# A change to a kernel

A Trainium2 kernel in raw Bass. Each change is traced through the code before it is run; then its result is given, and at the end why.

## The inputs

From the reference program:

~~~python
D_MODEL = 1024
BATCH = 1
SEQ = 1024
DEPTH = 2
DEC_BATCH = 8
DEC_SEQ = 4
PAST_LEN = 4096
PAGE_SIZE = 128
N_MIXERS = 2
N_ATTN_LAYERS = (DEPTH + 1) // 2
N_SSM_LAYERS = DEPTH // 2
N_HEADS = 8
Q_LORA = 384
KV_LORA = 256
QK_NOPE = 64
QK_ROPE = 32
QK_HEAD = QK_NOPE + QK_ROPE
V_HEAD = 64
ROPE_THETA = 10000.0
Q_BLOCK = 128
D_SSM = D_MODEL
SSM_GROUP = 16
N_GROUPS = D_SSM // SSM_GROUP
SSM_STATE = 64
DT_MIN = 0.001
DT_MAX = 0.1
D_FF = 2816
CONV_W = 3
NORM_EPS = 1e-6
kernel_name = 'mla_s5_convffn_hybrid_step'
~~~

The reference program's inputs, by name, type and shape:

~~~text
x_prompt: float32 [1, 1024, 1024]
x_sample: float32 [8, 4, 1024]
cache_ckv: float32 [1, 320, 128, 256]
cache_kpe: float32 [1, 320, 128, 32]
state_ssm_re: float32 [1, 8, 64, 64]
state_ssm_im: float32 [1, 8, 64, 64]
state_conv: float32 [2, 8, 2, 5632]
page_table: int32 [8, 32]
attn_norm: float32 [1, 1024]
attn_w_in: float32 [1, 1024, 672]
attn_q_lat_norm: float32 [1, 384]
attn_w_q_up: float32 [1, 384, 768]
attn_kv_lat_norm: float32 [1, 256]
attn_w_kv_up: float32 [1, 256, 1024]
attn_q_norm: float32 [1, 96]
attn_k_norm: float32 [1, 96]
attn_w_out: float32 [1, 512, 1024]
ssm_norm: float32 [1, 1024]
ssm_w_in: float32 [1, 1024, 1024]
ssm_log_dt: float32 [1, 64, 64]
ssm_a_re: float32 [1, 64, 64]
ssm_a_im: float32 [1, 64, 64]
ssm_b_re: float32 [1, 64, 64, 16]
ssm_b_im: float32 [1, 64, 64, 16]
ssm_c_re: float32 [1, 64, 16, 64]
ssm_c_im: float32 [1, 64, 16, 64]
ssm_d: float32 [1, 1024]
ssm_w_out: float32 [1, 1024, 2048]
ffn_norm: float32 [2, 1024]
ffn_w_up: float32 [2, 1024, 5632]
ffn_conv_w: float32 [2, 3, 5632]
ffn_conv_b: float32 [2, 5632]
ffn_w_down: float32 [2, 2816, 1024]
~~~

## The kernel

This version passes the check below. Parts that the changes do not touch are left out, as marked.

~~~python
import itertools
import math
from contextlib import ExitStack
import numpy as np
import concourse.bass as bass
from concourse import mybir
F32 = mybir.dt.float32
F32R = mybir.dt.float32r
I32 = mybir.dt.int32
ACT = mybir.ActivationFunctionType
ALU = mybir.AluOpType
AXX = mybir.AxisListType.X
P = 128
DM, KT = 1024, 8
TP, NSEQ, NDEC = 1024, 8, 4
TS = NSEQ * NDEC
T = TP + TS
# ... lines 18 to 20 left out
H, QL, KVL, NOPE, ROPE, VH = 8, 384, 256, 64, 32, 64
QKH = NOPE + ROPE
PROJ = QL + KVL + ROPE
SCALE = float(QKH) ** -0.5
# ... lines 25 to 27 left out
NB = TP // P + 1
def rows_of(b):
    return TS if isinstance(b, int) and b == NB - 1 else P
def staged(eng, step, first, last, total):
    for i in range(first):
        step(i)
    with eng.Fori(first, last) as i:
        step(i)
    for i in range(last, total):
        step(i)
def in_range(i, lag, n):
    return not isinstance(i, int) or 0 <= i - lag < n
def wait_at_least(eng, sem, value):
    if not isinstance(value, int) or value > 0:
        eng.wait_ge(sem, value)
def project(nc, io, resid, consts, keep):
    ident = consts["ident"]
    qT, kT, v_all, qT_s, kT_s, c_new = (keep[n] for n in ("qT", "kT", "v_all", "qT_s", "kT_s", "c_new"))
    with ExitStack() as ctx:
        def sb(name, shape, dt=F32):
            return ctx.enter_context(nc.sbuf_tensor("pj_" + name, shape, dt))
        def ps(name, shape):
            return ctx.enter_context(nc.psum_tensor("pj_" + name, shape, F32))
        def sem(name):
            return ctx.enter_context(nc.semaphore("pj_" + name))
        w_in = sb("w_in", [P, KT, PROJ])
        w_q = sb("w_q", [P, QL // P, H * QKH])
        w_kv = keep["w_kv"]
        g_x = sb("g_x", [P, KT])
        g_q = sb("g_q", [P, QL // P])
        g_kv = sb("g_kv", [P, KVL])
        g_qk = sb("g_qk", [QKH, 3])
        rope = sb("rope", [P, NB, 2, ROPE])
        xb = sb("xb", [P, DM])
        junk = sb("junk", [P, 2 * H * QKH])
        junk_x = keep["o_all"][:, 0:2, :].rearrange("p a n -> p (a n)")
        stat = sb("stat", [P, 16])
        stat_qk = sb("stat_qk", [P, 3, 2 * H])
        xT = keep["raw"][:, :].rearrange("p (k n) -> p k n", k=KT)
        proj = sb("proj", [P, PROJ])
# ... lines 68 to 73 stand in the diff
        turn = ps("turn", [P, 8, P])
        pj = ps("pj", [P, 2, 512])
        pq = ps("pq", [P, 2, 512])
        pkv = ps("pkv", [P, 2, 512])
        s5_in = sem("s5_in")
        wts_in = sem("wts_in")
        w_in_in = [sem(f"w_in_in{i}") for i in range(4)]
        g_x_in = sem("g_x_in")
        wq_in = sem("wq_in")
        wkv_in = sem("wkv_in")
        wq_scaled = sem("wq_scaled")
        x_in = sem("x_in")
        w_scaled = sem("w_scaled")
# ... lines 87 to 92 left out
        x_stored = sem("x_stored")
        pj_done = sem("pj_done")
        pj_kept = sem("pj_kept")
        l_sq = sem("l_sq")
        l_ms = sem("l_ms")
        l_sd = sem("l_sd")
        l_done = sem("l_done")
        l_out = sem("l_out")
# ... lines 101 to 106 stand in the diff
        qk_full = sem("qk_full")
        h_sq = sem("h_sq")
        h_ms = sem("h_ms")
        h_sd = sem("h_sd")
        h_done = sem("h_done")
        q_turned = sem("q_turned")
        q_kept = sem("q_kept")
        k_turned = sem("k_turned")
# ... lines 115 to 120 stand in the diff
        @block.sync
        def _(sp):
            def load_x(b):
                n = rows_of(b)
                wait_at_least(sp, x_sq, b)
                wait_at_least(sp, x_turned, b)
                src = io["x_sample"] if n == TS else io["x_prompt"][bass.ds(b * P, P), :]
# ... lines 128 to 132 left out
            for part in range(4):
                k = slice(2 * part, 2 * part + 2)
                sp.dma_start(w_in[:, k, :], w_src[:, k, :]).then_inc(w_in_in[part], 16)
# ... lines 136 to 143 left out
            sp.dma_start(w_kv[:, :, :], io["attn_w_kv_up"][0].rearrange("(k p) n -> p k n", p=P)).then_inc(wkv_in, 16)
            def step(i):
                if in_range(i, -1, NB) and not (isinstance(i, int) and i == 0):
                    load_x(i + 1)
                n = rows_of(i)
                sp.wait_ge(l_done, i + 1)
                if n == TS:
                    dst_c, dst_r = io["new_ckv_sample"], io["new_kpe_sample"]
                else:
# ... lines 153 to 164 stand in the diff
        def _(pool):
            def step(b):
                n = rows_of(b)
                pool.wait_ge(x_kept, b + 1)
                nc.gpsimd.tensor_copy(resid[:, :, cols(b)], xT[:, :, 0:n]).then_inc(x_stored, 1)
            step(0)
            pool.wait_ge(wts_in, 16 * 5)
            pool.wait_ge(wq_in, 16)
            for k in range(QL // P):
                nc.gpsimd.tensor_scalar(w_q[:, k, :], w_q[:, k, :], g_q[:, k:k + 1], None, ALU.mult).then_inc(wq_scaled, 1)
            nc.gpsimd.tensor_tensor(g_qk[:, 2:3], g_qk[:, 0:1], g_qk[:, 1:2], ALU.mult).then_inc(wq_scaled, 1)
            with nc.gpsimd.Fori(1, NB - 1) as b:
                step(b)
            step(NB - 1)
        @block.tensor
        def _(pe):
            def turn_x(b):
                n = rows_of(b)
                pe.wait_ge(x_in, (b + 1) * 16)
                wait_at_least(pe, l_kept, b - 1)
                wait_at_least(pe, k_kept, b - 2)
# ... lines 186 to 202 stand in the diff
                pe.wait_ge(l_done, b + 1)
                pe.wait_ge(x_kept, b + 1 + later)
                wait_at_least(pe, k_kept, b - 1)
                for k in range(5):
                    mm = nc.tensor.transpose(turn[:, k, 0:n], lat[0:n, k * P:(k + 1) * P], ident[0:n, 0:n])
                mm.then_inc(l_turned, 1)
            def queries(b):
                n = rows_of(b)
# ... lines 211 to 273 stand in the diff
                n = rows_of(b)
                act.wait_ge(x_in, (b + 1) * 16)
                wait_at_least(act, x_ms, b)
                nc.scalar.activation(junk_x[0:n, :], xb[0:n, :], ACT.Square, accum_out=stat[0:n, 0:1]).then_inc(x_sq, 1)
            def keep_xT(b):
                n = rows_of(b)
                act.wait_ge(x_turned, b + 1)
                wait_at_least(act, pj_done, b)
                wait_at_least(act, x_stored, b)
                nc.scalar.activation(xT[:, :, 0:n], turn[:, :, 0:n], ACT.Copy).then_inc(x_kept, 1)
            def block_root(b):
                n = rows_of(b)
                act.wait_ge(x_ms, b + 1)
                nc.scalar.activation(stat[0:n, 2:3], stat[0:n, 1:2], ACT.Sqrt).then_inc(x_sd, 1)
            def keep_latT(b):
                n = rows_of(b)
                act.wait_ge(l_turned, b + 1)
                wait_at_least(act, kv_done, b)
                nc.scalar.activation(latT[:, :, 0:n], turn[:, 0:5, 0:n], ACT.Copy).then_inc(l_kept, 1)
            def keep_proj(b):
                n = rows_of(b)
                act.wait_ge(pj_done, b + 1)
                act.wait_ge(x_rs, b + 1)
                wait_at_least(act, l_done, b)
                nc.scalar.activation(proj[0:n, :].rearrange("p (a n) -> p a n", a=2), pj[0:n, :, 0:PROJ // 2],
                                     ACT.Copy, scale=stat[0:n, 3:4]).then_inc(pj_kept, 1)
            def latent_squares(b):
                n = rows_of(b)
                act.wait_ge(pj_kept, b + 1)
                wait_at_least(act, l_ms, b)
                nc.scalar.activation(junk[0:n, 0:QL], proj[0:n, 0:QL], ACT.Square, scale=float(QL) ** -0.5,
                                     accum_out=stat[0:n, 4:5])
                nc.scalar.activation(junk[0:n, QL:QL + KVL], proj[0:n, QL:QL + KVL], ACT.Square, scale=float(KVL) ** -0.5,
                                     accum_out=stat[0:n, 5:6]).then_inc(l_sq, 1)
                act.wait_ge(l_ms, b + 1)
                nc.scalar.activation(stat[0:n, 8:10], stat[0:n, 6:8], ACT.Sqrt).then_inc(l_sd, 1)
            def keep_qT(b):
                n = rows_of(b)
# ... lines 312 to 336 stand in the diff
                nc.scalar.activation(stat_qk[0:n, 1, :], stat_qk[0:n, 0, :], ACT.Sqrt).then_inc(h_sd, 1)
# ... lines 338 to 367 stand in the diff
            def scale_rows():
                for k in range(KT):
                    if k % 2 == 0:
                        dve.wait_ge(w_in_in[k // 2], 16)
                    nc.vector.tensor_scalar(w_in[:, k, :], w_in[:, k, :], g_x[:, k:k + 1], None, ALU.mult).then_inc(w_scaled, 1)
            def block_scale(b):
                n = rows_of(b)
# ... lines 375 to 377 left out
            def block_inverse(b):
                n = rows_of(b)
                dve.wait_ge(x_sd, b + 1)
                wait_at_least(dve, pj_kept, b)
                nc.vector.reciprocal(stat[0:n, 3:4], stat[0:n, 2:3]).then_inc(x_rs, 1)
            def norm_latents(b):
                n = rows_of(b)
# ... lines 385 to 391 left out
                nc.vector.tensor_scalar(lat[0:n, 0:QL], proj[0:n, 0:QL], stat[0:n, 10:11], None, ALU.mult)
                nc.vector.scalar_tensor_tensor(out=lat[0:n, QL:], in0=proj[0:n, QL:QL + KVL], scalar=stat[0:n, 11:12],
                                               in1=g_kv[0:n, :], op0=ALU.mult, op1=ALU.mult)
                raw = proj[0:n, QL + KVL:]
                half = ROPE // 2
                at = NB - 1 if n == TS else b
# ... lines 398 to 403 left out
                if n == TS:
                    nc.vector.tensor_copy(c_new[:, 0:KVL], lat[0:n, QL:])
            def keep_kT(b):
                n = rows_of(b)
                dve.wait_ge(k_turned, b + 1)
                dst = kT_s[:, :, :] if n == TS else kT[:, :, bass.ds(b * P, P)]
                nc.vector.tensor_copy(dst, turn[0:QKH, :, 0:n]).then_inc(k_kept, 1)
            def norm_heads(b):
                n = rows_of(b)
# ... lines 413 to 419 stand in the diff
                nc.vector.tensor_tensor(rtmp[0:n, 1, :, half:], qr[:, :, 0:half],
# ... lines 421 to 427 stand in the diff
                    nc.vector.tensor_copy(v_all[0:n, b, :].rearrange("p (h d) -> p h d", h=H), kv[:, :, NOPE:]).then_inc(v_kept, 1)
                dve.wait_ge(h_sq, b + 1)
                nc.vector.tensor_reduce(stat_qk[0:n, 2, :], junk[0:n, :].rearrange("p (h d) -> p h d", d=QKH), AXX, ALU.add)
                dve.drain()
                nc.vector.tensor_scalar(stat_qk[0:n, 0, :], stat_qk[0:n, 2, :], EPS, None, ALU.add).then_inc(h_ms, 1)
            def scale_heads(b):
                n = rows_of(b)
# ... lines 435 to 441 stand in the diff
                    n = rows_of(i - 1)
                    nc.vector.tensor_copy(kpe[0:n, 3, :], kpe[0:n, 0, :])
# ... lines 444 to 450 stand in the diff
                if in_range(i, -1, NB):
                    block_scale(i + 1)
                if in_range(i, 1, NB):
                    scale_heads(i - 1)
                if in_range(i, -1, NB):
                    block_inverse(i + 1)
# ... lines 457 to 460 left out
            staged(dve, step, 3, NB - 2, NB + 2)
def make_constants(nc, ctx):
    ident = ctx.enter_context(nc.sbuf_tensor("ident", [P, P], F32))
    ones = ctx.enter_context(nc.sbuf_tensor("ones", [P, P], F32))
    cleared = ctx.enter_context(nc.semaphore("consts_cleared"))
    with nc.Block() as block:
        @block.gpsimd
        def _(pool):
            nc.gpsimd.memset(ident[:, :], 0.0).then_inc(cleared, 1)
            nc.gpsimd.memset(ones[:, :], 1.0)
            pool.wait_ge(cleared, 1)
            nc.gpsimd.affine_select(out=ident[:, :], in_=ident[:, :], compare_op=ALU.not_equal, fill=1.0,
                                    base=0, pattern=[[-1, P]], channel_multiplier=1)
    return {"ident": ident, "ones": ones}
L = 8
NK = TP // L
# ... lines 477 to 491 left out
def fold(flat, shape):
    names = [f"d{i}" for i in range(len(shape))]
    return flat.rearrange(f"p ({' '.join(names)}) -> p {' '.join(names)}", **dict(zip(names, shape))) if len(shape) > 1 else flat
# ... lines 495 to 501 left out
class EarlyInputs:
# ... lines 503 to 508 left out
    def load(self, sp, io, done):
        for n, name in enumerate(("ssm_log_dt", "ssm_a_re", "ssm_a_im")):
            sp.dma_start(self.natural[:, n, :], io[name][0].rearrange("(x a) p -> x (a p)", a=2)).then_inc(done, 16)
        for n, name in enumerate(("state_ssm_re", "state_ssm_im")):
# ... lines 513 to 515 left out
        for n, name in enumerate(("ssm_c_re", "ssm_c_im")):
# ... lines 517 to 520 left out
class Preparation:
    def __init__(self, nc, sb, sem, consts, early, bank):
        self.nc, self.consts, self.early, self.bank = nc, consts, early, bank
# ... lines 524 to 538 left out
    def on_sync(self, sp, io, prep_dram):
        for n, name in enumerate(("ssm_b_re", "ssm_b_im")):
# ... lines 541 to 547 left out
    def on_tensor(self, pe):
        nc, ident = self.nc, self.consts["ident"]
        for n in range(3):
            mm = nc.tensor.transpose(self.bank[:, 0, n * NPR:(n + 1) * NPR], self.early.natural[:, n, :], ident[0:NPR, 0:NPR])
        mm.then_inc(self.turned, 1)
        for n in range(2):
            for y in range(2):
                mm = nc.tensor.transpose(self.bank[:, 0, 512 + (2 * n + y) * P:512 + (2 * n + y + 1) * P], self.early.s_nat[:, n, y, :], ident[:, :])
# ... lines 556 to 561 left out
    def keep(self, act):
        nc = self.nc
        act.wait_ge(self.turned, 1)
        nc.scalar.activation(self.v[:, 0:3, :], self.bank[:, 0, 0:3 * NPR].rearrange("p (n x) -> p n x", n=3), ACT.Copy).then_inc(self.kept, 1)
# ... lines 566 to 696 left out
def attend_prompt(nc, io, consts, keep, o_all, prep_dram):
    ident, qT, kT, v_all = consts["ident"], keep["qT"], keep["kT"], keep["v_all"]
    NQ = TP // P
    NPROBS = 4
    with ExitStack() as ctx:
        def sb(name, shape, dt=F32):
            return ctx.enter_context(nc.sbuf_tensor("pa_" + name, shape, dt))
        def sem(name):
            return ctx.enter_context(nc.semaphore("pa_" + name))
# ... lines 706 to 713 left out
        turn = ctx.enter_context(nc.psum_tensor("pa_turn", [P, 2, 4, P], F32))
# ... lines 715 to 732 left out
        before = [sum(len(g) for g in groups[:i]) for i in range(NQ)]
# ... lines 734 to 737 left out
        def _(sp):
            sp.dma_start(keep["table"][:, :], io["page_table"]).then_inc(tab_in, 16)
# ... lines 740 to 802 left out
                    mm = nc.tensor.matmul(out[:, 1, (k * H + h) * TS:(k * H + h + 1) * TS], keep["wkT"][k][0:NOPE, h * P:(h + 1) * P],
                                          qT_s[0:NOPE, h, :], start=True, stop=True)
# ... lines 805 to 826 left out
        def _(dve):
# ... lines 828 to 837 left out
            def keep_probsT(h, i):
                n = h * NQ + i
                for x, (j, m) in enumerate(groups[i]):
                    if (before[i] + x) % 2 == 0:
# ... lines 842 to 846 left out
                        nc.vector.tensor_copy(probsT[:, i % 2, j:j + m, :], turn[:, 0, 0:m, :]).then_inc(pt_kept, 1)
# ... lines 848 to 855 left out
            def keep_cached_queries():
                dve.wait_ge(qc_done, KK)
                for k in range(KK):
                    nc.vector.tensor_copy(qc[:, k, :, :].rearrange("p b (h t) -> p b h t", h=H),
                                          out[:, 1, k * H * TS:(k + 1) * H * TS].rearrange("p (h b t) -> p b h t", h=H, b=NSEQ)).then_inc(qc_kept, 1)
# ... lines 861 to 881 left out
        def _(act):
# ... lines 883 to 892 left out
            def keep_probsT(h, i):
                n = h * NQ + i
                for x, (j, m) in enumerate(groups[i]):
                    if (before[i] + x) % 2 == 1:
# ... lines 897 to 900 left out
                        nc.scalar.activation(probsT[:, i % 2, j:j + m, :], turn[:, 1, 0:m, :], ACT.Copy).then_inc(pt_kept, 1)
# ... lines 902 to 915 left out
def attend_cache(nc, io, consts, keep, o_new, w_out):
    ident, ones = consts["ident"], consts["ones"]
# ... lines 918 to 926 left out
    with ExitStack() as ctx:
        def sb(name, shape, dt=F32):
            return ctx.enter_context(nc.sbuf_tensor("ca_" + name, shape, dt))
        def ps(name, shape):
            return ctx.enter_context(nc.psum_tensor("ca_" + name, shape, F32))
        def sem(name):
            return ctx.enter_context(nc.semaphore("ca_" + name))
        table = keep["table"]
        w_kv = keep["w_kv"][:, :, :].rearrange("p k (h d) -> p k h d", h=H)
# ... lines 936 to 1085 left out
        def _(pe):
# ... lines 1087 to 1100 left out
            def turn_kpe(b, p):
# ... lines 1102 to 1106 left out
                nc.tensor.transpose(tk, kpe[:, at, :, :].rearrange("p y d -> p (y d)"), ident[:, :]).then_inc(kpe_turned, 1)
# ... lines 1108 to 1140 left out
            def turn_top(b):
                if in_range(b, 1, NSEQ):
# ... lines 1143 to 1145 left out
                    nc.tensor.transpose(misc[0:QC, 0:P], top[:, :], ident[:, :]).then_inc(top_turned, 1)
# ... lines 1147 to 1178 left out
            def step(b):
                stream(b, page, {3: sum_mass, 5: turn_mean, 8: turn_top, 11: spread_top, 20: values})
# ... lines 1181 to 1188 left out
        def _(act):
            act.wait_ge(rope_put, 1)
            for y in range(GP):
                act.dma_start(q_rep[y * ROPE:(y + 1) * ROPE, :, :], q_rope[NOPE:QKH, :, :]).then_inc(rope_rep, 16)
# ... lines 1193 to 1204 left out
            def squares(b, p):
                n = b * NPAGE + p
                act.wait_ge(page_done, n + 1)
                if not isinstance(n, int) or n >= 2:
                    act.wait_ge(ss_done, n - 1)
                nc.scalar.activation(sq[:, p % 2, :].rearrange("p (a c) -> p a c", a=2), kn[:, p % 2, :, 0:HALF], ACT.Square).then_inc(sq_done, 1)
# ... lines 1211 to 1231 left out
            def root(b, g):
                act.wait_ge(ms_done, b * NG + g + 1)
                nc.scalar.activation(rms[:, 1, g % 2, :, :], rms[:, 0, g % 2, :, :], ACT.Sqrt, scale=1.0 / QKH, bias=eps[:, 0:1]).then_inc(sd_done, 1)
# ... lines 1235 to 1250 left out
            def step(b):
                if isinstance(b, int) and b == NSEQ:
                    behind(squares, b, 0)
                    behind(squares, b, 1)
                stream(b, page, {2: last_root, 6: keep_meanT, 15: lambda b: exponentials(b, 0), 16: lambda b: exponentials(b, 1),
                                 17: lambda b: exponentials(b, 2)})
            sequences(act, step)
        @block.vector
        def _(dve):
# ... lines 1260 to 1272 left out
            nc.vector.tensor_tensor(s_new[:, :, :, :].rearrange("p b h t -> p h b t"),
                                    rope_bank[0:TS, 0:H * TS].rearrange("p (h b t) -> p h b t", h=H, b=NSEQ),
                                    mask[:, :, :].unsqueeze(1).to_broadcast([TS, H, NSEQ, NDEC]), ALU.add).then_inc(ready, 1)
# ... lines 1276 to 1350 left out
            def row_top(b):
                if in_range(b, 1, NSEQ):
# ... lines 1353 to 1355 left out
                    nc.vector.tensor_scalar(top_diag[:, :], ident[0:QC, 0:QC], top_row[:, 0:1], None, ALU.mult).then_inc(diag_done, 1)
# ... lines 1357 to 1372 left out
            def step(b):
                if isinstance(b, int) and b == NSEQ:
                    behind(sums, b, 0)
                    behind(sums, b, 1)
                stream(b, page, {1: begin, 3: last_group, 4: mean, 5: column_top, 9: row_top,
                                 12: lambda b: shift(b, 0), 13: lambda b: shift(b, 1)})
            sequences(dve, step)
            dve.wait_ge(o_done, 1)
            nc.vector.tensor_copy(o_new[:, :], kn[0:TS, 0, 0, :]).then_inc(o_kept, 1)
# ... lines 1382 to 1395 left out
        mm = nc.tensor.matmul(out[0:n, b:b + 1], squares[:, b * P:b * P + n], ones[:, 0:1], start=True, stop=True)
# ... lines 1397 to 1401 left out
        mm = nc.tensor.matmul(out[c], ones[0:n, :], diagonals[0:n, TOKENS[c]], start=True, stop=True)
    return mm
BLOCKS = ((slice(0, P), slice(0, NB - 1)), (slice(0, TS), slice(NB - 1, NB)))
def add_attention(nc, io, consts, resid, o_all, o_new, inv, raw, w):
    ident = consts["ident"]
    KO = H * VH // P
    with ExitStack() as ctx:
        def sb(name, shape, dt=F32):
            return ctx.enter_context(nc.sbuf_tensor("ao_" + name, shape, dt))
        def sem(name):
            return ctx.enter_context(nc.semaphore("ao_" + name))
# ... lines 1413 to 1417 left out
        turn_2 = ctx.enter_context(nc.psum_tensor("ao_turn", [P, 2, 512], F32))
        acc = ctx.enter_context(nc.psum_tensor("ao_acc", [P, 2, NCH, 512], F32))
        turn = [x.rearrange("p (k n) -> p k n", k=KO) for x in (turn_2[:, 0, :], turn_2[:, 1, :], acc[:, 1, 0, :], acc[:, 1, 1, :], acc[:, 1, 2, :])]
# ... lines 1421 to 1460 left out
        def _(act):
            for b in range(NB):
                n = rows(b)
                act.wait_ge(turned, b + 1)
                nc.scalar.activation(oT_hi[:, :, b * P:b * P + n], turn[b % NTURN][:, :, 0:n], ACT.Copy).then_inc(hi_done, 1)
            for k in range(KO):
                nc.scalar.activation(w_hi[:, k, :], w[:, k, :], ACT.Copy).then_inc(w_split, 1)
            for k in range(KT - 1):
# ... lines 1469 to 1471 left out
                nc.scalar.activation(sq[:, k % 2, :], resid[:, k, :], ACT.Square).then_inc(squared, 1)
        @block.vector
        def _(dve):
            for b in range(NB):
                n = rows(b)
                dve.wait_ge(hi_done, b + 1)
                nc.vector.tensor_tensor(oT_lo[:, :, b * P:b * P + n], turn[b % NTURN][:, :, 0:n], oT_hi[:, :, b * P:b * P + n], ALU.subtract).then_inc(lo_done, 1)
# ... lines 1479 to 1494 left out
NPAIR = NT // GJ
NDP = KT * NCH
def ffn(nc, io, consts, resid, shared, layer, sum_after):
    ident = consts["ident"]
# ... lines 1499 to 1502 left out
    with ExitStack() as ctx:
        def sb(name, shape, dt=F32):
            return ctx.enter_context(nc.sbuf_tensor(pre + name, shape, dt))
        def sem(name):
            return ctx.enter_context(nc.semaphore(pre + name))
# ... lines 1508 to 1586 left out
        def _(sp):
# ... lines 1588 to 1605 left out
            def step(g):
                if not tiles_in(g):
                    return
                load_up(g * GJ + 1, 0)
                load_up(g * GJ + 1, 1)
                if has_next(g, 1):
                    load_up(g * GJ + 2, 0)
                load_down(g * GJ)
                if has_next(g, 1):
                    load_up(g * GJ + 2, 1)
                load_down(g * GJ + 1)
# ... lines 1617 to 1621 left out
            for n in range(NSEQ + 1):
                sp.wait_ge(last_kept, n // 4 + 1)
                dst = io["new_conv_prompt"][layer] if n == 0 else io["new_conv_sample"][layer, n - 1]
                sp.dma_start(dst.rearrange(rows, c=P), natural[:, n, :]).then_inc(last_out, 16)
# ... lines 1626 to 1635 left out
            def step(g):
                if not tiles_in(g):
                    return
                low_down(g, 0)
                low_down(g, 1)
# ... lines 1641 to 1692 left out
            def step(g):
                if tiles_in(g):
                    up_tile(g * GJ, 0)
                    if isinstance(g, int) and g == 0:
                        turn_small()
                    up_tile(g * GJ, 1)
                    if isinstance(g, int) and g == NPAIR - 1:
                        up_tile(g * GJ + 1, 0)
                        up_tile(g * GJ + 1, 1)
                if not isinstance(g, int) or g > 0:
                    if isinstance(g, int) and g == 1:
                        pe.wait_ge(ms_done, 2)
                        pe.wait_ge(small_kept, 3)
                    if isinstance(g, int) and g == NPAIR:
                        turn_last()
                    down_pair(g - 1)
                if tiles_in(g) and not (isinstance(g, int) and g == NPAIR - 1):
                    up_tile(g * GJ + 1, 0)
                    up_tile(g * GJ + 1, 1)
            pairs(pe, step)
        @block.scalar
        def _(act):
# ... lines 1715 to 1752 left out
            for k in range(KT):
                nc.scalar.activation(h_hi[:, k, :], resid[:, k, :], ACT.Copy, scale=gain[:, k:k + 1]).then_inc(h_hi_done, 1)
                if k == 1:
                    nc.scalar.activation(last_sq, resid[:, KT - 1, :], ACT.Square).then_inc(squared, 1)
# ... lines 1757 to 1770 left out
            def step(g):
                if not tiles_in(g):
                    return
                begin_conv(g * GJ, 0)
                high_up(g * GJ + 1, 0)
                begin_conv(g * GJ, 1)
                high_up(g * GJ + 1, 1)
                gate(g, 0)
                begin_conv(g * GJ + 1, 0)
                if isinstance(g, int) and g == NPAIR - 1:
                    begin_conv(g * GJ + 1, 1)
                    high_down(g, 0)
                    gate(g, 1)
                    high_down(g, 1)
                    return
                if has_next(g, 1):
                    high_up(g * GJ + 2, 0)
                high_down(g, 0)
                begin_conv(g * GJ + 1, 1)
                if has_next(g, 1):
                    high_up(g * GJ + 2, 1)
                high_down(g, 1)
                gate(g, 1)
# ... lines 1794 to 1799 left out
            if sum_after:
                for k in range(KT - 1):
# ... lines 1802 to 1804 left out
                    nc.scalar.activation(u_row[:, k % 2, 0:T], resid[:, k, :], ACT.Square).then_inc(tail_squared, 1)
        @block.vector
        def _(dve):
# ... lines 1808 to 1813 left out
            for k in range(KT):
# ... lines 1815 to 1824 left out
                if k == 6:
# ... lines 1826 to 1830 left out
                    nc.vector.tensor_tensor(diagonals[:, 0:TP].rearrange("p (b q) -> p b q", q=P), consts["ident"][:, :].unsqueeze(1).to_broadcast(shape),
                                            column[:, 1, 0:NB - 1].unsqueeze(2).to_broadcast(shape), ALU.mult).then_inc(diag_set, 1)
                    nc.vector.tensor_scalar(diagonals[0:TS, TP:], consts["ident"][0:TS, 0:TS], column[0:TS, 1, NB - 1:], None, ALU.mult).then_inc(diag_set, 1)
# ... lines 1834 to 1922 left out
            def step(g):
# ... lines 1924 to 1926 left out
                ends = isinstance(g, int) and g == NPAIR - 1
# ... lines 1928 to 1958 left out
def write_out(nc, io, consts, resid):
    ident = consts["ident"]
    with ExitStack() as ctx:
        def sem(name):
            return ctx.enter_context(nc.semaphore("wo_" + name))
        rows = ctx.enter_context(nc.sbuf_tensor("wo_rows", [P, 4, DM], F32))
        turn = ctx.enter_context(nc.psum_tensor("wo_turn", [P, 4, DM], F32))
# ... lines 1966 to 1980 left out
        def keep(eng, copy, b):
# ... lines 1982 to 1985 left out
            copy(rows[0:n, b % 4, :], turn[0:n, b % 4, :]).then_inc(kept[b % 2], 1)
# ... lines 1987 to 1995 left out
        def _(sp):
            for b in range(NB):
                n = n_of(b)
                sp.wait_ge(kept[b % 2], b // 2 + 1)
                dst = io["y_sample"] if n == TS else io["y_prompt"][b * P:(b + 1) * P, :]
                sp.dma_start(dst, rows[0:n, b % 4, :]).then_inc(out[b % 4], 16)
# ... lines 2002 to 2005 left out
GPB = 3
def s5_layer(nc, io, consts, resid, shared, prep_dram):
    ident = consts["ident"]
# ... lines 2009 to 2014 left out
    with ExitStack() as ctx:
        def sb(name, shape, dt=F32):
            return ctx.enter_context(nc.sbuf_tensor("sm_" + name, shape, dt))
        def ps(name, shape):
            return ctx.enter_context(nc.psum_tensor("sm_" + name, shape, F32))
        def sem(name):
            return ctx.enter_context(nc.semaphore("sm_" + name))
# ... lines 2022 to 2048 left out
        def carve(shape):
            n = int(np.prod(shape))
            first = next(at)
# ... lines 2052 to 2075 left out
        w_in = sem("w_in")
# ... lines 2077 to 2103 left out
        k_kept = sem("k_kept")
# ... lines 2105 to 2109 left out
        v_kept = sem("v_kept")
# ... lines 2111 to 2143 left out
        def place(x, a):
            bank, col = (wide[:, a, :], x) if x < GPB else (corner, a)
# ... lines 2146 to 2151 left out
        def _(sp):
            w_src = io["ssm_w_in"][0].rearrange("(k p) n -> p k n", p=P)
            gate_src = io["ssm_w_out"][0].rearrange("(k p) n -> p k n", p=P)
            def load_w(m):
# ... lines 2156 to 2160 left out
                sp.dma_start(w, rows).then_inc(w_in, 16)
# ... lines 2162 to 2179 left out
            def load_u(m):
# ... lines 2181 to 2186 left out
                dst = u[m % 2]
# ... lines 2188 to 2195 left out
            def send_y(m):
                sp.wait_ge(gelu_done, Y_PARTS * (m + 1))
                rows = y_dram[m * P:(m + 1) * P, :]
                def send(j, cols, n, first):
                    sp.dma_start(rows[:, cols:cols + n].rearrange("(g c) k -> c g k", c=GC),
                                 y[j * GC:(j + 1) * GC, m % 2, :, first:first + n]).then_inc(y_out[m % 2], 16)
# ... lines 2202 to 2240 left out
            for n in range(2):
                dst = io[("new_ssm_re_sample", "new_ssm_im_sample")[n]][0].rearrange(pairs_of, a=2)
                for half in range(2):
                    sp.dma_start(dst[half * P:(half + 1) * P, :], s_nat[:, n, half, :]).then_inc(stored, 16)
                dst = io[("new_ssm_re_prompt", "new_ssm_im_prompt")[n]][0, 0].rearrange("(x a) p -> x (a p)", a=2)
                sp.dma_start(dst, out_prompt[:, n, :]).then_inc(stored, 16)
# ... lines 2247 to 2251 left out
        def _(pool):
# ... lines 2253 to 2282 left out
            nc.gpsimd.tensor_tensor(d_wide[:, :, :], d_wide[:, :, :], ident[0:GC, 0:GC].unsqueeze(1).to_broadcast([GC, NG, GC]), MUL).then_inc(d_ready, 1)
# ... lines 2284 to 2316 left out
        def _(pe):
            def project(m):
                pe.wait_ge(w_lo_done, m + 1)
                if m >= 1:
                    pe.wait_ge(evac_done, m)
                    pe.wait_ge(gain_kept, 2 * m)
                    pe.wait_ge(k_kept, m)
# ... lines 2324 to 2360 left out
            def state_inputs(m):
# ... lines 2362 to 2365 left out
                else:
                    pe.wait_ge(v_kept, m)
# ... lines 2368 to 2378 left out
            def group_outputs(m):
# ... lines 2380 to 2398 left out
                if m == KT - 2:
                    pe.wait_ge(v_kept, KT)
# ... lines 2401 to 2407 left out
            def gate(n, first, stop):
                if first == 0:
                    pe.wait_ge(w_lo_done, KT + n + 1)
                    if n == 0:
                        pe.wait_ge(gain_kept, 2 * KT)
                        pe.wait_ge(k_kept, KT)
# ... lines 2414 to 2457 left out
        def _(act):
# ... lines 2459 to 2505 left out
            def gelu(m):
                if m >= 2:
                    act.wait_ge(y_out[m % 2], 16 * Y_SENDS * (m // 2))
                for b in range(Y_PARTS):
                    own = slice(b, 2 * GPB, 2) if b < 2 else slice(2 * GPB, GK)
                    n = GPB if b < 2 else 2
                    bank = (wide[:, 0, :], wide[:, 1, :], corner)[b]
# ... lines 2513 to 2592 left out
        def _(dve):
# ... lines 2594 to 2645 left out
            def rotate(m):
# ... lines 2647 to 2651 left out
                turn = phase[m % 2]
# ... lines 2653 to 2738 left out
def build(nc, io):
# ... lines 2740 to 2745 left out
    with ExitStack() as ctx:
        def sb(name, shape, stack=ctx, dt=F32):
            return stack.enter_context(nc.sbuf_tensor(name, shape, dt))
# ... lines 2749 to 2754 left out
        with ExitStack() as mixer:
            keep = {"gains": gains, "inv": inv, "raw": raw, "qT_s": sb("qT_s", [QKH, H, TS], mixer), "kT_s": sb("kT_s", [QKH, H, TS], mixer),
# ... lines 2757 to 2759 left out
            keep["w_kv"] = sb("w_kv", [P, KVL // P, H * (NOPE + VH)], mixer)
# ... lines 2761 to 2765 left out
                keep["kT"] = sb("kT", [QKH, H, TP], prompt)
# ... lines 2767 to 2822 left out
~~~

## The check

Each version is built for the chip and then run in the instruction-level simulator with its race detector on. The run must end, and the outputs must be finite and agree with the reference within bounds. A version can fail by a data race, a semaphore race, a deadlock, NaN or inf, wrong values, a read of memory that it has not written, or a refusal by the build. The simulator fills memory that was never written with NaN and refuses most reads of bytes that still belong to an earlier tile.

## Change 1, to the kernel above

~~~diff
--- before.py
+++ after.py
@@ -68,6 +68,7 @@
         kpe = sb("kpe", [P, 4, ROPE])
         latT = sb("latT", [P, 5, P])
         qk = sb("qk", [P, 2 * H, QKH])
+        qk_s = sb("qk_s", [TS, 2 * H, QKH])
         spare = keep["o_all"][:, :, :].rearrange("p b n -> p (b n)")[:, -(QL + KVL + 2 * H * ROPE):]
         lat = spare[:, 0:QL + KVL]
         rtmp = spare[:, QL + KVL:].rearrange("p (a h r) -> p a h r", a=2, h=H)
@@ -101,6 +102,7 @@
         l_turned = sem("l_turned")
         l_kept = sem("l_kept")
         q_done = sem("q_done")
+        pq_kept = sem("pq_kept")
         kv_done = sem("kv_done")
         qk_kept = sem("qk_kept")
         v_kept = sem("v_kept")
@@ -115,6 +117,8 @@
         wk_turned = sem("wk_turned")
         wk_kept = sem("wk_kept")
         k_kept = sem("k_kept")
+        def heads_of(b):
+            return qk_s if rows_of(b) == TS else qk
         def cols(b):
             return slice(TP, T) if isinstance(b, int) and b == NB - 1 else bass.ds(b * P, P)
         block = ctx.enter_context(nc.Block())
@@ -153,12 +157,16 @@
                     dst_c, dst_r = io["new_ckv_prompt"][bass.ds(i * P, P), :], io["new_kpe_prompt"][bass.ds(i * P, P), :]
                 sp.dma_start(dst_c, lat[0:n, QL:]).then_inc(l_out, 16)
                 sp.dma_start(dst_r, kpe[0:n, 0, :]).then_inc(l_out, 16)
-            staged(sp, step, 1, NB - 2, NB)
+            step(0)
+            with sp.Fori(1, NB - 2) as i:
+                step(i)
+            step(NB - 2)
             with nc.allow_non_contiguous_dma(reason="small gain vectors"):
                 for n, src in enumerate((io["ffn_norm"][0:1], io["ffn_norm"][1:2], io["ssm_norm"])):
                     sp.dma_start(keep["gains"][:, n, :], src.rearrange("a (k p) -> p (a k)", p=P)).then_inc(s5_in, 16)
             early = EarlyInputs(keep["o_all"])
             early.load(sp, io, s5_in)
+            step(NB - 1)
             sp.wait_ge(s5_in, 16 * (early.loads + 3))
             sp.wait_ge(l_out, 32 * NB)
         @block.gpsimd
@@ -186,17 +194,22 @@
                 for k in range(KT):
                     mm = nc.tensor.transpose(turn[:, k, 0:n], xb[0:n, k * P:(k + 1) * P], ident[0:n, 0:n])
                 mm.then_inc(x_turned, 1)
+            def latent(b, h, k):
+                n = rows_of(b)
+                return nc.tensor.matmul(pj[0:n, h, 0:PROJ // 2], xT[:, k, 0:n], w_in[:, k, h * PROJ // 2:(h + 1) * PROJ // 2],
+                                        start=(k == 0), stop=(k == KT - 1))
             def latents(b):
-                n = rows_of(b)
                 pe.wait_ge(x_kept, b + 1)
                 wait_at_least(pe, pj_kept, b)
-                for h in range(2):
+                if isinstance(b, int) and b == 0:
                     for k in range(KT):
-                        if isinstance(b, int) and b == 0 and h == 0:
-                            pe.wait_ge(w_scaled, k + 1)
-                        mm = nc.tensor.matmul(pj[0:n, h, 0:PROJ // 2], xT[:, k, 0:n],
-                                              w_in[:, k, h * PROJ // 2:(h + 1) * PROJ // 2],
-                                              start=(k == 0), stop=(k == KT - 1))
+                        pe.wait_ge(w_scaled, k + 1)
+                        for h in range(2):
+                            mm = latent(b, h, k)
+                else:
+                    for h in range(2):
+                        for k in range(KT):
+                            mm = latent(b, h, k)
                 mm.then_inc(pj_done, 1)
             def turn_latents(b, later):
                 n = rows_of(b)
@@ -211,63 +224,86 @@
                 if isinstance(b, int) and b == 0:
                     pe.wait_ge(wq_scaled, QL // P + 1)
                 pe.wait_ge(l_kept, b + 1)
-                wait_at_least(pe, qk_kept, b)
+                wait_at_least(pe, pq_kept, b)
                 for h in range(2):
                     for k in range(3):
                         mm = nc.tensor.matmul(pq[0:n, h, 0:QL], latT[:, k, 0:n], w_q[:, k, h * QL:(h + 1) * QL],
                                               start=(k == 0), stop=(k == 2))
                 mm.then_inc(q_done, 1)
-            def keys_values(b):
+            def keys_values(b, h):
                 n = rows_of(b)
-                if isinstance(b, int) and b == 0:
-                    pe.wait_ge(wkv_in, 16)
-                wait_at_least(pe, v_kept, b)
-                for h in range(2):
-                    for k in range(2):
-                        mm = nc.tensor.matmul(pkv[0:n, h, :], latT[:, 3 + k, 0:n], w_kv[:, k, h * 512:(h + 1) * 512],
-                                              start=(k == 0), stop=(k == 1))
-                mm.then_inc(kv_done, 1)
+                if h == 0:
+                    if isinstance(b, int) and b == 0:
+                        pe.wait_ge(wkv_in, 16)
+                    wait_at_least(pe, v_kept, b)
+                for k in range(2):
+                    mm = nc.tensor.matmul(pkv[0:n, h, :], latT[:, 3 + k, 0:n], w_kv[:, k, h * 512:(h + 1) * 512],
+                                          start=(k == 0), stop=(k == 1))
+                if h == 1:
+                    mm.then_inc(kv_done, 1)
             def turn_heads(b, first, done):
                 n = rows_of(b)
                 for h in range(H):
-                    mm = nc.tensor.transpose(turn[0:QKH, h, 0:n], qk[0:n, first + h, :], ident[0:n, 0:n])
+                    mm = nc.tensor.transpose(turn[0:QKH, h, 0:n], heads_of(b)[0:n, first + h, :], ident[0:n, 0:n])
                 mm.then_inc(done, 1)
-            def turn_key_weights():
+            def turn_key_weights(k):
                 heads = w_kv[:, :, :].rearrange("p k (h d) -> p k h d", h=H)
-                pe.wait_ge(pj_kept, NB)
-                for k, bank in enumerate((pj, pq)):
-                    if k == 1:
-                        pe.wait_ge(qk_kept, NB)
-                    for h in range(H):
-                        mm = nc.tensor.transpose(bank[0:NOPE, h // 4, (h % 4) * P:(h % 4 + 1) * P], heads[:, k, h, 0:NOPE], ident[:, :])
-                    mm.then_inc(wk_turned, 1)
+                pe.wait_ge((pj_kept, pq_kept)[k], NB)
+                bank = (pj, pq)[k]
+                for h in range(H):
+                    mm = nc.tensor.transpose(bank[0:NOPE, h // 4, (h % 4) * P:(h % 4 + 1) * P], heads[:, k, h, 0:NOPE], ident[:, :])
+                mm.then_inc(wk_turned, 1)
+            def turn_queries(b):
+                pe.wait_ge(h_done, b + 1)
+                wait_at_least(pe, k_kept, b)
+                turn_heads(b, 0, q_turned)
+            def turn_keys(b):
+                pe.wait_ge(q_kept, b + 1)
+                turn_heads(b, H, k_turned)
             def step(i):
+                if in_range(i, 1, NB) and in_range(i, 2, NB):
+                    turn_latents(i - 1, 1)
+                latents(i)
+                if in_range(i, 1, NB) and not in_range(i, 2, NB):
+                    turn_latents(i - 1, 1)
+                if in_range(i, 2, NB):
+                    pe.wait_ge(l_kept, i)
+                    turn_queries(i - 2)
                 if in_range(i, 1, NB):
-                    turn_latents(i - 1, 1 if in_range(i, 0, NB) else 0)
-                if in_range(i, 0, NB):
-                    latents(i)
-                ends = isinstance(i, int) and i == NB
-                if ends:
-                    queries(i - 1)
-                    keys_values(i - 1)
-                if in_range(i, 2, NB):
-                    pe.wait_ge(h_done, i - 1)
-                    wait_at_least(pe, k_kept, i - 2)
-                    pe.wait_ge(l_kept, i if in_range(i, 1, NB) else i - 1)
-                    turn_heads(i - 2, 0, q_turned)
-                if in_range(i, 1, NB) and not ends:
                     queries(i - 1)
                 if in_range(i, 2, NB):
-                    pe.wait_ge(q_kept, i - 1)
-                    turn_heads(i - 2, H, k_turned)
-                if in_range(i, 1, NB) and not ends:
-                    keys_values(i - 1)
-                if ends:
-                    turn_key_weights()
-                if in_range(i, -1, NB):
-                    turn_x(i + 1)
+                    turn_keys(i - 2)
+                if in_range(i, 1, NB):
+                    keys_values(i - 1, 0)
+                turn_x(i + 1)
+                if in_range(i, 1, NB):
+                    keys_values(i - 1, 1)
+            def last_steps():
+                turn_latents(NB - 2, 1)
+                latents(NB - 1)
+                pe.wait_ge(l_kept, NB - 1)
+                turn_queries(NB - 3)
+                queries(NB - 2)
+                turn_keys(NB - 3)
+                keys_values(NB - 2, 0)
+                turn_latents(NB - 1, 0)
+                keys_values(NB - 2, 1)
+                queries(NB - 1)
+                keys_values(NB - 1, 0)
+                keys_values(NB - 1, 1)
+                turn_key_weights(0)
+                turn_queries(NB - 2)
+                turn_key_weights(1)
+                turn_keys(NB - 2)
+                turn_queries(NB - 1)
+                turn_keys(NB - 1)
             turn_x(0)
-            staged(pe, step, 3, NB - 2, NB + 2)
+            for i in range(3):
+                step(i)
+            with pe.Fori(3, NB - 2) as i:
+                step(i)
+            step(NB - 2)
+            last_steps()
         @block.scalar
         def _(act):
             def squares(b):
@@ -312,25 +348,32 @@
                 act.wait_ge(q_turned, b + 1)
                 dst = qT_s[:, :, :] if n == TS else qT[:, :, bass.ds(b * P, P)]
                 nc.scalar.activation(dst, turn[0:QKH, :, 0:n], ACT.Copy, scale=g_qk[:, 2:3]).then_inc(q_kept, 1)
-            def keep_qk(b):
+            def keep_queries(b):
                 n = rows_of(b)
                 act.wait_ge(q_done, b + 1)
-                wait_at_least(act, k_turned, b)
-                nc.scalar.activation(qk[0:n, 0:H, :].rearrange("p (a h) d -> p a (h d)", a=2), pq[0:n, :, 0:QL], ACT.Copy)
+                if n != TS:
+                    wait_at_least(act, k_turned, b)
+                nc.scalar.activation(heads_of(b)[0:n, 0:H, :].rearrange("p (a h) d -> p a (h d)", a=2), pq[0:n, :, 0:QL], ACT.Copy).then_inc(pq_kept, 1)
+            def keep_keys(b):
+                n = rows_of(b)
                 act.wait_ge(kv_done, b + 1)
                 kv = pkv[0:n, :, :].rearrange("p a (h d) -> p (a h) d", h=4)
-                nc.scalar.activation(qk[0:n, H:2 * H, 0:NOPE], kv[:, :, 0:NOPE], ACT.Copy).then_inc(qk_kept, 1)
+                nc.scalar.activation(heads_of(b)[0:n, H:2 * H, 0:NOPE], kv[:, :, 0:NOPE], ACT.Copy).then_inc(qk_kept, 1)
+            def keep_last_kT():
+                act.wait_ge(k_turned, NB - 1)
+                nc.scalar.activation(kT[:, :, TP - P:TP], turn[0:QKH, :, :], ACT.Copy).then_inc(k_kept, 1)
             def head_squares(b):
                 n = rows_of(b)
                 act.wait_ge(qk_full, b + 1)
                 wait_at_least(act, h_ms, b)
-                nc.scalar.activation(junk[0:n, :], qk[0:n, :, :].rearrange("p h d -> p (h d)"), ACT.Square,
+                nc.scalar.activation(junk[0:n, :], heads_of(b)[0:n, :, :].rearrange("p h d -> p (h d)"), ACT.Square,
                                      scale=float(QKH) ** -0.5).then_inc(h_sq, 1)
-            def keep_key_weights():
-                act.wait_ge(x_stored, NB)
-                for k, (dst, bank) in enumerate(zip(keep["wkT"], (pj, pq))):
-                    act.wait_ge(wk_turned, k + 1)
-                    nc.scalar.activation(dst[0:NOPE, 0:H * P].rearrange("p (a n) -> p a n", a=2), bank[0:NOPE, :, :], ACT.Copy).then_inc(wk_kept, 1)
+            def keep_key_weights(k):
+                if k == 0:
+                    act.wait_ge(x_stored, NB)
+                act.wait_ge(wk_turned, k + 1)
+                nc.scalar.activation(keep["wkT"][k][0:NOPE, 0:H * P].rearrange("p (a n) -> p a n", a=2), (pj, pq)[k][0:NOPE, :, :],
+                                     ACT.Copy).then_inc(wk_kept, 1)
             def head_roots(b):
                 n = rows_of(b)
                 act.wait_ge(h_ms, b + 1)
@@ -338,30 +381,49 @@
             def step(i):
                 if in_range(i, 1, NB):
                     keep_latT(i - 1)
-                if in_range(i, 0, NB):
-                    keep_proj(i)
+                keep_proj(i)
                 if in_range(i, 2, NB):
                     keep_qT(i - 2)
-                if in_range(i, 0, NB):
-                    latent_squares(i)
+                if not in_range(i, 1, NB):
+                    keep_xT(i + 1)
+                latent_squares(i)
                 if in_range(i, 1, NB):
-                    keep_qk(i - 1)
-                if in_range(i, -1, NB):
+                    keep_queries(i - 1)
                     keep_xT(i + 1)
-                if in_range(i, 1, NB):
+                    keep_keys(i - 1)
                     head_squares(i - 1)
-                if isinstance(i, int) and i == NB:
-                    keep_key_weights()
-                if in_range(i, -1, NB):
-                    squares(i + 1)
+                squares(i + 1)
                 if in_range(i, 1, NB):
                     head_roots(i - 1)
-                if in_range(i, -1, NB):
-                    block_root(i + 1)
+                block_root(i + 1)
+            def last_steps():
+                keep_latT(NB - 2)
+                keep_proj(NB - 1)
+                keep_qT(NB - 3)
+                latent_squares(NB - 1)
+                keep_queries(NB - 2)
+                keep_latT(NB - 1)
+                keep_keys(NB - 2)
+                head_squares(NB - 2)
+                head_roots(NB - 2)
+                keep_queries(NB - 1)
+                keep_keys(NB - 1)
+                keep_key_weights(0)
+                keep_qT(NB - 2)
+                head_squares(NB - 1)
+                keep_key_weights(1)
+                keep_last_kT()
+                head_roots(NB - 1)
+                keep_qT(NB - 1)
             squares(0)
             keep_xT(0)
             block_root(0)
-            staged(act, step, 3, NB - 2, NB + 2)
+            for i in range(3):
+                step(i)
+            with act.Fori(3, NB - 2) as i:
+                step(i)
+            step(NB - 2)
+            last_steps()
         @block.vector
         def _(dve):
             dve.wait_ge(g_x_in, 16)
@@ -413,7 +475,7 @@
                 half = ROPE // 2
                 dve.wait_ge(qk_kept, b + 1)
                 at = NB - 1 if n == TS else b
-                qr = qk[0:n, 0:H, NOPE:]
+                qr = heads_of(b)[0:n, 0:H, NOPE:]
                 nc.vector.tensor_tensor(rtmp[0:n, 0, :, :], qr, rope[0:n, at, 0:1, :].to_broadcast([n, H, ROPE]), ALU.mult)
                 nc.vector.tensor_tensor(rtmp[0:n, 1, :, 0:half], qr[:, :, half:],
                                         rope[0:n, at, 1:2, 0:half].to_broadcast([n, H, half]), ALU.mult)
@@ -421,7 +483,7 @@
                                         rope[0:n, at, 1:2, half:].to_broadcast([n, H, half]), ALU.mult)
                 dve.drain()
                 nc.vector.tensor_tensor(qr, rtmp[0:n, 0, :, :], rtmp[0:n, 1, :, :], ALU.add)
-                nc.vector.tensor_copy(qk[0:n, H:2 * H, NOPE:],
+                nc.vector.tensor_copy(heads_of(b)[0:n, H:2 * H, NOPE:],
                                       kpe[0:n, 3:4, :].to_broadcast([n, H, ROPE])).then_inc(qk_full, 1)
                 kv = pkv[0:n, :, :].rearrange("p a (h d) -> p (a h) d", h=4)
                 if n != TS:
@@ -435,7 +497,7 @@
                 dve.wait_ge(h_sd, b + 1)
                 nc.vector.reciprocal(stat_qk[0:n, 2, :], stat_qk[0:n, 1, :])
                 dve.drain()
-                nc.vector.tensor_tensor(qk[0:n, :, :], qk[0:n, :, :],
+                nc.vector.tensor_tensor(heads_of(b)[0:n, :, :], heads_of(b)[0:n, :, :],
                                         stat_qk[0:n, 2, :].unsqueeze(2).to_broadcast([n, 2 * H, QKH]), ALU.mult).then_inc(h_done, 1)
             def step(i):
                 if in_range(i, 1, NB):
@@ -444,7 +506,7 @@
                     dve.drain()
                 if in_range(i, 0, NB):
                     norm_latents(i)
-                if in_range(i, 2, NB):
+                if in_range(i, 2, NB) and not (isinstance(i, int) and i == NB):
                     keep_kT(i - 2)
                 if in_range(i, 1, NB):
                     norm_heads(i - 1)
~~~

### Trace

1. Hunks in order.
 - (a) New SBUF tensor `qk_s`, `[TS, 2 * H, QKH]`.
 - (b) New semaphore `pq_kept`; helper `heads_of`.
 - (c) Sync: `early.load` moves ahead of `step(NB - 1)`.
 - (d) PE: `latents(0)` interleaves the halves of `pj`; `keys_values` is split by half of `pkv`; `queries` waits on `pq_kept`; new step order and `last_steps`.
 - (e) ACT: `keep_qk` splits into `keep_queries` and `keep_keys`; `keep_last_kT` is added; `keep_key_weights` takes k; new order and `last_steps`.
 - (f) DVE: `heads_of` replaces `qk`; `keep_kT(7)` is dropped.

2. PE and ACT, first trips. PE step 0 runs `latents(0)` (`x_kept` 1, `w_scaled` k+1), then `turn_x(1)`. ACT step 0 runs `keep_proj(0)`, `keep_xT(1)`, `latent_squares(0)`. PE step 1 runs `latents(1)` before `turn_latents(0, 1)`, which waits `x_kept` 2; `keep_xT(1)` in ACT step 0 provides it. Then `queries(0)`, half a key product, and `turn_x(2)` with `l_kept` ≥ 1. No cycle appears.

3. Interleaving in `latents(0)`: do two open groups clear each other's bits? `pj` is `[P, 2, 512]` fp32, so h=0 and h=1 are separate 2 KiB banks. The Trainium skill's PSUM page gives a first matmul's zero region as one bank, so neither clears the other.

4. Middle trip, i=5.
 - PE: `turn_latents(4)` waits `l_done` 5, `x_kept` 6, `k_kept` 4; `latents(5)`; `l_kept` 5; `turn_queries(3)` with `h_done` 4; `queries(4)`; `turn_keys(3)` with `q_kept` 4; half of `keys_values(4)`; `turn_x(6)` with `k_kept` 4; the other half.
 - ACT: `keep_latT(4)`, `keep_proj(5)`, `keep_qT(3)`, `latent_squares(5)`, `keep_queries(4)` (`q_done` 5, `k_turned` 4), `keep_xT(6)`, `keep_keys(4)` (`kv_done` 5), `head_squares(4)`.
 - DVE: `norm_latents(5)`, then `keep_kT(3)`, which provides the `k_kept` 4 that `turn_x(6)` needs.
 Each wait is met by something earlier. `turn` changes hands only after `x_kept`, `l_kept`, `q_kept` or `k_kept`. `pq` is rewritten after `pq_kept`; `pkv` after `v_kept`, which follows `qk_kept` on DVE.

5. The end, NB=9.
 - PE: `turn_latents(7)`, `latents(8)`, `turn_queries(6)`, `queries(7)`, `turn_keys(6)`. `turn_latents(8, 0)` waits `l_done` 9 and `k_kept` 7, both from DVE step 8. `queries(8)` waits `l_kept` 9 and `pq_kept` 8.
 - ACT reaches `keep_latT(8)` after `keep_queries(7)`; its `kv_done` 8 comes from `keys_values(7, 1)`, which PE issues before `queries(8)`.
 - `turn_key_weights(0)` needs `pj_kept` 9; `turn_queries(7)` needs `h_done` 8 from DVE step 8, fed by `head_roots(7)`.
 - `turn_key_weights(1)` needs `pq_kept` 9; `turn_keys(7)` needs `q_kept` 8.
 - `turn_queries(8)` needs `k_kept` 8, now from ACT's `keep_last_kT`, and `h_done` 9. `keep_kT(8)` raises `k_kept` to 9. No deadlock.

6. Two engines now increment `k_kept`. Could DVE's ninth increment stand in for ACT's eighth? `keep_kT(8)` waits `k_turned` 9; that transpose follows `turn_queries(8)`, which waited for `k_kept` 8. DVE's seventh comes earlier, because `turn_latents(8, 0)` waited for 7. The counts are ordered.

7. `qk_s` contents: `keep_queries(8)` writes heads 0 to 7, `keep_keys(8)` writes the NOPE part of heads 8 to 15, and `norm_heads(8)` copies `kpe` into the rest before `qk_full`. Every element is written before `head_squares(8)`. Dropping the `k_turned` wait for the sample block is sound because block 7 uses `qk`.

8. Early loads are now issued after `l_done` 8, while `squares(8)` may still write `junk_x`, the first 1024 floats of `o_all`. Do they overlap? The offsets in `EarlyInputs` are left out. The middle of `o_all`, 4096 - 1024 - 1152 = 1920 floats, could hold 384 + 512 + 1024 of inputs exactly, so the overlap is possible but not shown.

9. PSUM: `turn`, `pj`, `pq` and `pkv` take two banks each, eight in all, unchanged.

10. SBUF. `qk_s` adds 16 × 96 × 4 = 6144 bytes, and the language allocator reserves that on all partitions although only 32 rows are used. The function already hides `lat`, `rtmp`, `junk_x` and `xT` inside other tensors, so the total is added in bytes per partition.
 - Weights and gains: `w_in` 21504, `w_q` 9216, `w_kv` 8192, `g_x`, `g_q`, `g_kv`, `g_qk` 1080. Sum 39992.
 - Work tiles: `rope` 2304, `xb` 4096, `junk` 6144, `stat` and `stat_qk` 256, `proj` 2688, `kpe` 512, `latT` 2560, `qk` 6144. Sum 24704; running 64696.
 - Live across phases: `qT_s` and `kT_s` 2048, `kT` 32768, `qT` with the same indexing 32768, `v_all` of 8 × 512 floats 16384, `o_all` of 8 × 512 floats 16384. Sum 100352; running 165048.
 - `resid`, 8 × 1056 floats, 33792; `ident` and `ones` 1024; `raw` at least 4096, as it holds `xT`. Running 203960.
 - `c_new` at least 1024, `gains` 96. Running 205080.

11. Second transposed key weight: `keep["wkT"]` has two entries, each written as `[0:NOPE, 0:H*P]`, so 4096 bytes each. One can be `raw`, which explains `act.wait_ge(x_stored, NB)`. The other needs a further live buffer of 4096 bytes; `inv`, carried in `keep` beside `raw`, is a natural home. Its allocation is left out. With it the old total is about 209176 bytes, plus the page table.

12. Limit: the Trainium skill's SBUF page gives about 208 KiB usable on trn2 after the DMA scratch, 212992 bytes. The old total leaves about 3.8 KB. With `qk_s` it is 209176 + 6144 = 215320, over by about 2.3 KB. Without the separate second `wkT` buffer it would be 211224, and fit. The verdict therefore turns on that buffer being separate, which its use in `attend_prompt` suggests: `o_all`, the other roomy place, is written in that phase.

13. Weighing. Waits, PSUM handovers and `k_kept` counts close. The early load against `junk_x` is a possible race but depends on unseen offsets. The space total precedes any run and probably exceeds the limit, because `qk_s` is a new tensor rather than a view of an existing one. The forecast is a refusal by the build for lack of SBUF, with moderate confidence because some allocations are not printed.

Verdict before the run: the build refuses it (chance of passing: 40 in 100).

### Result

The version passed the check. It also gave the right result on a Trainium2 chip.

## Why change 1 passed

A near version deadlocked:

~~~text
DeadlockException: Deadlock detected!
simulate(): machine quiescent with 11 timeline(s) still parked — deadlock:
  Core 0: DVE waits for SP, SP waits for DVE.
  The program has branches, so an instruction said to be still to come may never run.
  Core 0: DVE is stuck at I-937 (TensorScalarPtr, kernel.py:454): pj_l_out (Sem126) is 0 and must be >= 32. SP I-93 (DMACopy, kernel.py:158) would add 16, but SP is stuck at it; 7 more instructions would add to it.
[cut]
~~~

From that version to this one:

~~~diff
--- before.py
+++ after.py
@@ -158,6 +158,6 @@
                 sp.dma_start(dst_c, lat[0:n, QL:]).then_inc(l_out, 16)
                 sp.dma_start(dst_r, kpe[0:n, 0, :]).then_inc(l_out, 16)
-            step(1)
-            with sp.Fori(2, NB - 2) as i:
+            step(0)
+            with sp.Fori(1, NB - 2) as i:
                 step(i)
             step(NB - 2)
~~~

The order in which SP peels its steps is an easy place to break, because the change rewrites `staged(sp, step, 1, NB - 2, NB)` by hand. With NB = 9 the new code runs `step(0)`, trips 1 to 6, `step(7)` and, after the early loads, `step(NB - 1)`: nine steps. Each adds 16 twice to `l_out`, 288 in all, which is exactly what `sp.wait_ge(l_out, 32 * NB)` asks.

`step(0)` skips `load_x`, so it can look redundant, but it stores block 0's latents. The near version began at `step(1)`. Its message shows DVE stuck at a TensorScalarPtr with `pj_l_out` 0, needing 32, and SP stuck at a DMACopy that would add 16. Line 158 is the first store in `step`, and line 454, by the diff's line offsets, is the `tensor_scalar` into `lat`. The pair is therefore block 1's rewrite of `lat`, waiting for block 0's store, and block 1's store behind `sp.wait_ge(l_done, i + 1)` with i = 1; the 7 further adders are the rest of the near version's eight store instructions. DVE's own wait line is left out; the message supplies its value. The near version's eight steps could reach only 256 in any case.

The rule comes from the code and the message: every block's store must have finished before the next block overwrites `lat`, so it must be issued without waiting for that next block. The handovers on PE, ACT and DVE also hold; `k_kept` reaches 8 by `keep_last_kT` and 9 by `keep_kT(8)`.

The trace in hindsight. Steps 10 to 12, and the forecast that step 13 drew from them, went wrong. The printed shapes were multiplied correctly, but the sum mixed them with allocations not printed. Step 11 proposed `inv` as a "natural home" for the second `wkT` entry and then charged 4096 bytes for it. Step 12's own figures are 211224 bytes without that charge, under 212992, and 215320 with it, so the refusal rested on one guessed buffer. The accepted build shows that the forecast of a total over the kernel's limit was wrong; it does not show whether the sum or the assumed limit was at fault. A total that cannot be formed from the printed lines should not have carried the verdict.

No step counted SP's staging, `step(0)` to `step(NB - 1)` against `sp.wait_ge(l_out, 32 * NB)`; the printed lines allow it.

The possible race of step 8, the early loads against `junk_x`, does not appear in the passing version: the race detector accepted it. The offsets are left out, so the print does not show why. Steps 2, 3, 5 to 7 and 9 hold. Step 4 has one false value: `turn_latents(4)` waits for `k_kept` 3, not 4, because its line is `wait_at_least(pe, k_kept, b - 1)`. A wait for 4 there could never be met, since `keep_kT(3)` waits for `turn_keys(3)`, which PE issues later in the same trip.

To carry over. When a staged loop is unrolled by hand, count each engine's trips, including a first one that skips its load, against the semaphore total that later waits demand. A space sum that needs an unprinted buffer to cross the limit does not establish a refusal.
